# A change to a kernel

A Trainium2 kernel in Tile for eight cores. Each change is traced through the code before it is run; then its result is given, and at the end why.

## The inputs

From the reference program:

~~~python
D_MODEL = 2048
BATCH = 1
SEQ = 256
DEPTH = 2
HEAD_DIM = 64
EPS = 1e-6
NEG = -1e30
A_WIDTH = D_MODEL // 2
A_BLOCKS = 16
A_BLOCK = A_WIDTH // A_BLOCKS
CONV_WIDTH = 4
RG_C = 8.0
B_HEADS = (D_MODEL // 2) // HEAD_DIM
B_WIDTH = B_HEADS * HEAD_DIM
DILATION_PAIRS = ((128, 1), (512, 4), (2048, 16))
EVEN_IN = 2 * A_WIDTH + 3 * B_WIDTH
EVEN_MIX = A_WIDTH + B_WIDTH
C_HEADS = D_MODEL // (2 * HEAD_DIM)
C_QK = HEAD_DIM
C_V = 2 * HEAD_DIM
ODD_IN = C_HEADS * (4 * C_QK + C_V)
ODD_MIX = C_HEADS * C_V
Q_BLOCK = 128
ROPE_THETA = 500000.0
ROT_DIM = HEAD_DIM // 4
D_FF = -(-8 * D_MODEL // (3 * 256)) * 256
N_EVEN = (DEPTH + 1) // 2
N_ODD = DEPTH // 2
kernel_name = "hybrid_rglru_dilated_diffattn_encoder"
~~~

The reference program's inputs, by name, type and shape, before any split over the cores:

~~~text
x: bfloat16 [1, 256, 2048]
norm_mix_pre: bfloat16 [2, 2048]
norm_mix_post: bfloat16 [2, 2048]
norm_ffn_pre: bfloat16 [2, 2048]
norm_ffn_post: bfloat16 [2, 2048]
ev_w_in: bfloat16 [1, 2048, 5120]
ev_conv_w: bfloat16 [1, 4, 1024]
ev_conv_b: bfloat16 [1, 1024]
ev_w_r: bfloat16 [1, 2, 16, 64, 64]
ev_b_r: bfloat16 [1, 2, 1024]
ev_w_i: bfloat16 [1, 2, 16, 64, 64]
ev_b_i: bfloat16 [1, 2, 1024]
ev_lam: bfloat16 [1, 2, 1024]
ev_w_out: bfloat16 [1, 2048, 2048]
od_w_in: bfloat16 [1, 2048, 6144]
od_lam_q1: bfloat16 [1, 64]
od_lam_k1: bfloat16 [1, 64]
od_lam_q2: bfloat16 [1, 64]
od_lam_k2: bfloat16 [1, 64]
od_subln: bfloat16 [1, 128]
od_w_out: bfloat16 [1, 2048, 2048]
ffn_w_gate: bfloat16 [2, 2048, 5632]
ffn_w_up: bfloat16 [2, 2048, 5632]
ffn_w_down: bfloat16 [2, 5632, 2048]
~~~

## The kernel

This version passes the check below. Parts that the changes do not touch are left out, as marked.

~~~python
import math
import ml_dtypes
import numpy as np
import concourse.bass as bass
from concourse import mybir
BF = mybir.dt.bfloat16
F32 = mybir.dt.float32
ACT = mybir.ActivationFunctionType
OP = mybir.AluOpType
AX = mybir.AxisListType
GROUPS = [list(range(8))]
ALL = ("core_a", "core_b", "hbm")
SYNC = mybir.DependencyInfo(mybir.DependencyClass.Sync, mybir.DependencyReason.DATA)
LAM_INIT = 0.8 - 0.6 * math.exp(-0.3)
EPS = 1e-6
def input_shard_spec():
    return {
        "ev_conv_w": (None, None, ALL),
        "ev_conv_b": (None, ALL),
        "ev_w_r": (None, None, ALL, None, None),
        "ev_b_r": (None, None, ALL),
        "ev_w_i": (None, None, ALL, None, None),
# ... lines 23 to 37 left out
    def tiles(m):
        return m.reshape(2, 128, 256).transpose(1, 0, 2).reshape(128, 512)
# ... lines 40 to 56 left out
class Weaver:
    def __init__(self):
        self.t = 0.0
        self.marks = {}
        self.side = []
    def mark(self, name):
        self.marks[name] = self.t
    def add(self, gen, delay=0.0):
        self.side.append([self.t + delay, gen])
    def _step(self, s):
        try:
            v = next(s[1])
        except StopIteration:
            self.side.remove(s)
            return
        s[0] = v if isinstance(v, str) else self.t + v
    def _ready(self, s):
        if isinstance(s[0], str):
            if s[0] not in self.marks:
                return math.inf
            s[0] = self.t
        return s[0]
    def poll(self):
        while True:
            best = min(self.side, key=self._ready, default=None)
            if best is None or self._ready(best) > self.t:
                return
            self._step(best)
    def run(self, main):
        for v in main:
            if isinstance(v, str):
                self.until(v)
            elif isinstance(v, tuple):
                self.advance(v[0])
            else:
                self.t += v
                self.poll()
    def advance(self, t):
        while self.side and min(self._ready(s) for s in self.side) <= t:
            self.t = max(self.t, min(self._ready(s) for s in self.side))
            self.poll()
        self.t = max(self.t, t)
    def until(self, name):
        while name not in self.marks:
            nxt = min(self._ready(s) for s in self.side)
            self.t = max(self.t, nxt)
            self.poll()
    def drain(self):
        while self.side:
            self.t = max(self.t, min(self._ready(s) for s in self.side))
            self.poll()
def kernel(tc, ins, outs):
# ... lines 109 to 114 left out
    E = mybir.EngineType
    with tc.sbuf_pool(name="wts", bufs=1) as wp, tc.sbuf_pool(name="cst", bufs=1) as cp, \
            tc.sbuf_pool(name="act", bufs=1) as ap_, tc.psum_pool(name="ps", bufs=1) as pp, \
            tc.manual_schedule(engines={E.PE, E.Activation, E.DVE, E.SP, E.Pool}):
        def T(shape, dt=BF, name=None, tag=None, bufs=1):
            return ap_.tile(shape, dt, name=name, tag=tag or name, bufs=bufs)
        def acc(name="acc", dt=F32):
            return pp.tile([128, 512 if dt == F32 else 1024], dt, name=name, tag="acc", bufs=3)
        def gu(name="gu", dt=F32):
            return pp.tile([128, 512 if dt == F32 else 1024], dt, name=name, tag="gu", bufs=3)
        def small(name="sm", dt=F32):
            return pp.tile([128, 512 if dt == F32 else 1024], dt, name=name, tag="sm", bufs=2)
        V, S, PE, PO = nc.vector, nc.scalar, nc.tensor, nc.gpsimd
        W = Weaver()
        chain = []
        M = {}
        hold = []
        def load(dst, src, depth=3):
            i = nc.sync.dma_start(out=dst, in_=src)
            if len(chain) >= depth:
                tc.add_manual_dep(i.ins, chain[-depth].name, SYNC, reason="pace")
            while hold:
                tc.add_manual_dep(i.ins, hold.pop().name, SYNC, reason="exchange first")
            chain.append(i.ins)
            return i
        ones = cp.tile([128, 128], BF, name="ones")
        V.memset(ones[:], 1.0)
        zeros = cp.tile([128, 128], BF, name="zeros")
        V.memset(zeros[:], 0.0)
        wri = cp.tile([128, 4, 128], BF, name="wri")
        V.memset(wri[:], 0.0)
        x = ins["x"]
        xh = []
        for h in range(2):
            t = T([128, 2048], name=f"x{h}", tag="part", bufs=2)
            nc.sync.dma_start(out=t[:], in_=x[0, h * 128:(h + 1) * 128, :])
            xh.append(t)
        prm = cp.tile([16, 128], BF, name="prm")
        lamt = cp.tile([128, 2], BF, name="lamt")
        first = cp.tile([128, 768], BF, name="first")
        prm2 = cp.tile([16, 128], BF, name="prm2")
        nc.scalar.dma_start(out=prm[0:16], in_=ins["norm_mix_pre"][0].rearrange("(k p) -> k p", p=128))
        with nc.allow_non_contiguous_dma(reason="small parameters"):
            nc.scalar.dma_start(out=lamt[:], in_=bass.AP(ins["ev_lam"], 0, [[1, 128], [128, 2]]), allow_slow_non_contiguous=True)
        for lo, n, src in ((0, 4, ins["ev_conv_w"][0]), (4, 1, ins["ev_conv_b"][:, :]),
                           (5, 2, ins["ev_b_r"][0]), (7, 2, ins["ev_b_i"][0])):
            nc.gpsimd.dma_start(out=prm2[lo:lo + n], in_=src)
        nc.sync.dma_start(out=first[:], in_=first_d[:, :])
        ident, rot, cosT, sinT = first[:, 0:128], first[:, 128:256], first[:, 256:512], first[:, 512:768]
        pid = nc.sync.partition_id()
        win0 = ins["ev_w_in"][0].rearrange("(k p) n -> p k n", p=128)
        wa = wp.tile([128, 2, 16, 128], BF, name="wa", tag="wi", bufs=3)
        wb = wp.tile([128, 2, 16, 128], BF, name="wb", tag="wi", bufs=3)
        wc = wp.tile([128, 2, 16, 128], BF, name="wc", tag="wi", bufs=3)
        wxr, wq, wk, wv, wg = wa[:, 0], wa[:, 1], wb[:, 0], wb[:, 1], wc[:, 0]
        def wload(dst, o):
            load(dst, win0[:, :, bass.ds(pid * 128 + o, 128)])
        wload(wxr, 1024)
        for g, key in enumerate(("ev_w_r", "ev_w_i")):
            for b in range(2):
                nc.sync.dma_start(out=wri[b * 64:(b + 1) * 64, g * 2:g * 2 + 2, b * 64:(b + 1) * 64],
                                  in_=ins[key][0, :, b].rearrange("d e f -> e d f"))
        for dst, o in ((wq, 2048), (wk, 3072)):
            wload(dst, o)
        masks = cp.tile([128, 1024], BF, name="masks")
        nc.sync.dma_start(out=masks[:], in_=masks_d[:, :])
        for dst, o in ((wg, 0), (wv, 4096)):
            wload(dst, o)
        wo0 = wp.tile([128, 2, 2048], BF, name="wo0", tag="wo")
        for j in range(2):
            load(wo0[:, j], ins["ev_w_out"][0, bass.ds(pid * 128 + 1024 * j, 128), :])
        xres = []
        for h in range(2):
            t = T([128, 256], BF, name=f"xres{h}")
            nc.sync.dma_start(out=t[:], in_=x[0, bass.ds(pid * 16 + 128 * h, 16), :].rearrange("p (f n) -> (p f) n", f=8))
            xres.append(t)
        group = cp.tile([128, 128], F32, name="group")
        nc.sync.dma_start(out=group[:], in_=group_d[:, :])
        gain = {}
        def gload(nm, l, eng):
            t = cp.tile([128, 256], BF, name=f"{nm}{l}")
            eng.dma_start(out=t[:], in_=bass.AP(ins[nm], l * 2048, [[0, 16], [256, 8], [1, 256]]))
            gain[nm, l] = t
        gload("norm_mix_post", 0, nc.sync)
        gload("norm_ffn_pre", 0, nc.sync)
        ffnw = {}
        d5 = wp.tile([128, 2048], BF, name="d5")
        PO.memset(d5[64:128], 0.0)
        def load_ffn(l):
            g = ins["ffn_w_gate"][l].rearrange("(k p) n -> p k n", p=128)
            u = ins["ffn_w_up"][l].rearrange("(k p) n -> p k n", p=128)
            G, U, D = [], [], []
            ffnw[l] = G, U, D
            for q in range(4):
                for lst, src, nm in ((G, g, "g"), (U, u, "u")):
                    t = wp.tile([128, 4, 704], BF, name=f"{nm}{q}_{l}", tag=f"{nm}{q}")
                    lst.append(t)
                    for k in range(2):
                        load(t[:, 2 * k:2 * k + 2], src[:, q * 4 + 2 * k:q * 4 + 2 * k + 2, :])
                        yield
            for q in range(6):
                n = 128 if q < 5 else 64
                t = wp.tile([128, 2048], BF, name=f"d{q}_{l}", tag=f"d{q}") if q < 5 else d5
                load(t[0:n], ins["ffn_w_down"][l, q * 128:q * 128 + n, :])
                D.append(t)
                yield
        def take(gen, n):
            for _ in range(n):
                next(gen, None)
        ffn0 = load_ffn(0)
        take(ffn0, 6)
        hid5 = [T([128, 128], name=f"hid5{h}") for h in range(2)]
        for h in range(2):
            PO.memset(hid5[h][:], 0.0)
        epsc = cp.tile([128, 4], F32, name="epsc")
        V.memset(epsc[:], 0.0)
        V.memset(epsc[:, 0:1], EPS)
        V.memset(epsc[:, 3:4], EPS)
        mhalf = cp.tile([128, 2], F32, name="mhalf")
        V.memset(mhalf[:], -0.5)
        xrp = T([128, 260], name="xrp")
        V.memset(xrp[:], 0.0)
        va0 = T([128, 2, 2, 64], name="va0")
        vaug = T([128, 2, 2, 128], name="vaug")
        def rstd(dst, ms, n=1):
            PO.tensor_tensor(dst, ms, mhalf[:, 0:n], OP.pow)
        def spin(n):
            if not n:
                return
            ps = small("spin")
            for _ in range(n):
                PE.matmul(ps[:, 0:128], ones[:], ones[:], start=True, stop=True)
        h0T = T([128, 16, 256], name="h0T")
        root = 2048.0 ** -0.5
        par = cp.tile([128, 32], F32, name="par")
        gT, cwT, cbT = par[:, 0:16], par[:, 16:20], par[:, 20:21]
        sp = cp.tile([128, 2], F32, name="sp")
        warm = cp.tile([128, 2], F32, name="warm")
        S.activation(warm[:], ones[:, 0:2], ACT.Softplus)
        onef = cp.tile([128, 1], F32, name="onef")
        PO.memset(onef[:], 1.0)
        r0 = []
        for h in range(2):
            ss = T([128, 2], F32, name=f"ss0{h}")
            junk = T([128, 1024], name="junk", tag="aa")
            junk2 = T([128, 1024], name="junkv", tag="uu")
            S.activation(junk[:], xh[h][:, 0:1024], ACT.Square, scale=root, accum_out=ss[:, 0:1])
            V.scalar_tensor_tensor(junk2[:], xh[h][:, 1024:2048], 1.0 / 2048, xh[h][:, 1024:2048], OP.mult, OP.mult,
                                   accum_out=ss[:, 1:2])
            ms = T([128, 1], F32, name=f"ms0{h}")
            V.tensor_scalar(ms[:], ss[:, 0:1], ss[:, 1:2], EPS, OP.add, OP.add)
            r = T([128, 1], F32, name=f"r0{h}")
            rstd(r[:], ms[:])
            r0.append(r)
        V.tensor_scalar(xh[0][:], xh[0][:], r0[0][:], None, OP.mult)
        spin(68)
        pt = small("prmT", BF)
        PE.transpose(pt[:, 0:16], prm[0:16], ident[0:16, 0:16])
        V.tensor_scalar(xh[1][:], xh[1][:], r0[1][:], None, OP.mult)
        V.tensor_copy(par[:, 0:16], pt[:, 0:16])
        S.activation(sp[:], lamt[:], ACT.Softplus, scale=-1.0)
        S.activation(warm[:], sp[:], ACT.Tanh)
        for q in range(2):
            for h in range(2):
                pt = acc("pt0", BF)
                for j in range(8):
                    PE.transpose(pt[:, j * 128:(j + 1) * 128], xh[h][:, (q * 8 + j) * 128:(q * 8 + j + 1) * 128], ident)
                src = pt[:].rearrange("p (a b) -> p a b", a=8)
                na = 3 + q
                for j in range(na):
                    S.mul(h0T[:, q * 8 + j, h * 128:(h + 1) * 128], src[:, j], gT[:, q * 8 + j:q * 8 + j + 1])
                V.tensor_tensor(h0T[:, q * 8 + na:q * 8 + 8, h * 128:(h + 1) * 128], src[:, na:8],
                                gT[:, q * 8 + na:q * 8 + 8].unsqueeze(2).to_broadcast([128, 8 - na, 128]), OP.mult)
            if not q:
                pt = small("prmT", BF)
                PE.transpose(pt[:, 0:9], prm2[0:9], ident[0:9, 0:9])
                V.tensor_copy(par[:, 16:25], pt[:, 0:9])
        convd = cp.tile([128, 4, 128], BF, name="convd")
        for k in range(4):
            PO.tensor_scalar(convd[:, k], ident, cwT[:, k:k + 1], None, OP.mult)
        sp4 = cp.tile([128, 2], F32, name="sp4")
        V.tensor_scalar(sp4[:], sp[:], 4.0, None, OP.mult)
        spn4 = cp.tile([128, 2], F32, name="spn4")
        V.tensor_scalar(spn4[:], sp[:], -4.0, None, OP.mult)
        brh = cp.tile([128, 4], F32, name="brh")
        PO.tensor_scalar(brh[:], par[:, 21:25], 0.5, None, OP.mult)
        def rope(dst, raw, ps, csl, n):
            t1 = T([128, 512], BF, name="rope1", bufs=2)
            t2 = T([128, 512], BF, name="rope2", bufs=2)
            a1 = t1[:, 0:raw.shape[1] * n].rearrange("p (a b) -> p a b", b=n)
            a2 = t2[:, 0:raw.shape[1] * n].rearrange("p (a b) -> p a b", b=n)
            cb = cosT[:, csl].unsqueeze(1).to_broadcast([128, raw.shape[1], n])
            sb = sinT[:, csl].unsqueeze(1).to_broadcast([128, raw.shape[1], n])
            V.tensor_tensor(a1, raw, cb, OP.mult)
            V.tensor_tensor(a2, ps, sb, OP.mult)
            V.tensor_tensor(dst, a1, a2, OP.add)
        def a2a(part, tag, half):
            recv = T([128, 8, 256], name=f"rcv_{tag}", tag=f"rcv{half}")
            with tc.collective(replica_groups=GROUPS, shared_outs=[recv[:]], sems=1, stream=f"a2a{half}") as cc:
                (sem,) = cc.sems
                inc = cc.remote_dma_broadcast_einops(recv[:], part[:], remote_sem=sem,
                                                     rearrange="R (S p) (f n) -> S (p f) R n", sizes=dict(f=8, S=8))
                cc.wait_inc(sem, inc, acquire=[recv[:]])
            return recv
        def gather(src, dst, half):
            with tc.collective(replica_groups=GROUPS, shared_outs=[dst], sems=1, stream=f"ag{half}") as cc:
                (sem,) = cc.sems
                inc = cc.remote_dma_broadcast_einops(dst, src, remote_sem=sem, repeat="R p f -> S p R f")
                cc.wait_inc(sem, inc, acquire=[dst])
        def project(half, lhs, w, scale, tag, got, need=None, bank=acc, mid=None):
            part = T([128, 2048], name=f"part_{tag}", tag="part", bufs=2)
            last = len(lhs) - 1
            pss = [bank(), bank()]
            def mm(n, i):
                PE.matmul(pss[n % 2][:], lhs[i], w[i][:, n * 512:(n + 1) * 512], start=i == 0, stop=i == last)
            def evac(n):
                dst = part[:, n * 512:(n + 1) * 512]
                if n % 2 or mid and n:
                    M["part", tag] = S.mul(dst, pss[n % 2][:], scale).ins
                else:
                    V.tensor_scalar(dst, pss[n % 2][:], scale, None, OP.mult)
            for n in range(2):
                for i in range(last):
                    mm(n, i)
                yield 0.263 * last
            if need:
                yield need
            for n in range(2):
                mm(n, last)
                evac(n)
            W.mark(f"pj0_{tag}")
            yield 0.53
            if mid:
                yield mid
            pss[0] = bank()
            for i in range(last + 1):
                mm(2, i)
            evac(2)
            yield 0.263 * (last + 1)
            for c in range(1536, 2048, 256):
                ps = bank()
                for i in range(last + 1):
                    PE.matmul(ps[:, 0:256], lhs[i], w[i][:, c:c + 256], start=i == 0, stop=i == last)
                if c == 1536 or mid:
                    M["part", tag] = S.mul(part[:, c:c + 256], ps[:, 0:256], scale).ins
                else:
                    M["part", tag] = V.tensor_scalar(part[:, c:c + 256], ps[:, 0:256], scale, None, OP.mult).ins
                yield 0.132 * (last + 1)
            W.mark(f"pj_{tag}")
            if mid:
                yield "r1_f00"
            got["recv"] = a2a(part, tag, half)
        own = {}
        def selfstat(half, src):
            st = T([128, 4], F32, name=f"stat{half}", bufs=2)
            junk = T([128, 256], name="junk2", tag="junk2", bufs=2)
            S.activation(junk[:], src, ACT.Square, accum_out=st[:, 3:4])
            own[half] = st
        def norm_chain(got, half, gpost, gpre, tag, layout, start=3.2, last=False, exposed=(0, 0, 0), after=None, hidden=False):
            slack = 1.5 if after else 1.15 if hidden and not last else 1.0
            calm = tag in ("f11", "m10")
            if after:
                yield after
            yield start
            recv = got["recv"]
            xr_, st = xres[half], own[half]
            n = 1 if last else 4
            if not last:
                ug = T([128, 256], F32, name="ug")
                xg = T([128, 256], F32, name="xg", bufs=2)
                V.tensor_tensor(xg[:], xr_[:], gpre[:], OP.mult)
            ps = small("smc")
            if hidden:
                s2 = T([128, 2, 256], F32, name="rsum", tag="aa")
# ... lines 389 to 418 left out
            yield 1.1 * slack
            ps2 = small("stc")
            PE.matmul(ps2[:, 0:n], group[:], st[:, 0:n], start=True, stop=True)
            W.mark(f"stc_{tag}")
# ... lines 423 to 458 left out
            if calm:
                both = small("ptc", BF)
                pts = [both[:, 0:128], both[:, 128:256]]
            else:
                pts = [small("ptc", BF)[:, 0:128], acc("ptc", BF)[:, 0:128]]
            for j in range(2):
                PE.transpose(pts[j], hb[:, j * 128:(j + 1) * 128], ident)
# ... lines 466 to 479 left out
            gather(hl[:], hT[:], half)
            got["hT"] = hT
            M["xn", tag] = V.scalar_tensor_tensor(xn[:], u[:], r1[:], xr_[:], OP.mult, OP.add).ins
            xres[half] = xn
# ... lines 484 to 486 left out
        def glu(hid, g, u, lst, m):
            a = len(lst)
            th = T([128, 2, 128], F32, name="th", bufs=2)
            w1 = T([128, 2, 128], F32, name="w1", bufs=2)
            S.activation(th[0:m, 0:a], g, ACT.Tanh, scale=0.5)
            V.scalar_tensor_tensor(w1[0:m, 0:a], th[0:m, 0:a], 1.0, g, OP.add, OP.mult)
            for j, i in enumerate(lst):
                V.tensor_tensor(hid[i][0:m], w1[0:m, j], u[:, j], OP.mult)
        def ffn_up(half, got, w, tag, inside=None):
            yield tag
            G, U, D = w
            hT = got["hT"]
            hv = hT[:].rearrange("n r (k t) -> n r k t", k=16)
            hid = [T([128, 128], name=f"hid{i}", bufs=2) for i in range(5)] + [hid5[half]]
            got["hid"] = hid
            def up(ps, col, src, i):
                for k in range(16):
                    PE.matmul(ps[:, col * 128:(col + 1) * 128], src[k // 4][:, k % 4, i * 128:(i + 1) * 128],
                              hv[:, :, k, :], start=k == 0, stop=k == 15)
                    if k % 4 == 3:
                        yield 0.264
            for pair in ((0, 1), (2, 3)):
                ps = gu()
                for j, i in enumerate(pair):
                    yield from up(ps, 2 * j, G, i)
                    yield from up(ps, 2 * j + 1, U, i)
                v = ps[:].rearrange("p (a g t) -> p a g t", a=2, g=2)
                glu(hid, v[:, :, 0], v[:, :, 1], pair, 128)
                if inside is not None and not pair[0]:
                    yield from inside
            ps = gu()
            for k in range(16):
                for o, src in ((0, G), (64, U)):
                    PE.matmul(ps[o:o + 64, 256:384], src[k // 4][:, k % 4, 640:704], hv[:, :, k, :], start=k == 0, stop=k == 15)
                if k % 4 == 3:
                    yield 0.264
            glu(hid, ps[0:64, 256:384].unsqueeze(1), ps[64:128, 256:384].unsqueeze(1), (5,), 64)
            ps = gu()
            yield from up(ps, 0, G, 4)
            yield from up(ps, 1, U, 4)
            glu(hid, ps[:, 0:128].unsqueeze(1), ps[:, 128:256].unsqueeze(1), (4,), 128)
        def ffn_up_early(half, got, w, tag):
            yield tag
            G, U, D = w
            hv = got["hT"][:].rearrange("n r (k t) -> n r k t", k=16)
            hid = [T([128, 128], name=f"hid{i}", bufs=2) for i in range(5)] + [hid5[half]]
            got["hid"] = hid
            pss = [gu() for _ in range(3)]
            for ps in pss:
                PE.matmul(ps[:], zeros[:], first[:, 0:512], start=True, stop=False)
            for q in range(4):
                for i in (0, 1, 2, 3, 5, 4):
                    ps = pss[i // 2]
                    for kk in range(4):
                        k = 4 * q + kk
                        se = dict(start=False, stop=False)
                        rhs = hv[:, :, k, :]
                        if i == 5:
                            for o, src in ((0, G), (64, U)):
                                PE.matmul(ps[o:o + 64, 256:384], src[q][:, kk, 640:704], rhs, **se)
                        else:
                            PE.matmul(ps[:, (i % 2) * 256:(i % 2) * 256 + 128], G[q][:, kk, i * 128:(i + 1) * 128], rhs, **se)
                    if i != 5:
                        for kk in range(4):
                            k = 4 * q + kk
                            PE.matmul(ps[:, (i % 2) * 256 + 128:(i % 2) * 256 + 256], U[q][:, kk, i * 128:(i + 1) * 128],
                                      hv[:, :, k, :], start=False, stop=k == 15 and i in (1, 3, 4))
                    yield 0.53
                    if q == 3 and i in (1, 3):
                        v = ps[:].rearrange("p (a g t) -> p a g t", a=2, g=2)
                        glu(hid, v[:, :, 0], v[:, :, 1], (i - 1, i), 128)
            ps = pss[2]
            glu(hid, ps[0:64, 256:384].unsqueeze(1), ps[64:128, 256:384].unsqueeze(1), (5,), 64)
            glu(hid, ps[:, 0:128].unsqueeze(1), ps[:, 128:256].unsqueeze(1), (4,), 128)
        def ffn_down(half, got, w, tag):
            hid = got["hid"]
            D = w[2]
            order = (0, 1, 2, 3, 5, 4)
            lhs = [hid[i][:] for i in order]
            yield from project(half, lhs, [D[i][:] for i in order], 0.5, tag, got)
        def colproj(ps, w):
            for k in range(16):
                PE.matmul(ps, w[:, k, :], h0T[:, k, :], start=k == 0, stop=k == 15)
                if k % 2 == 1:
                    yield 0.264
        def diag(dst, negm):
            V.tensor_scalar(dst, ident, negm, None, OP.mult)
        def main0():
            yield (10.8,)
            ps = gu()
            yield from colproj(ps[:, 0:256], wxr)
            V.tensor_copy(xrp[:, 2:258], ps[:, 0:256])
            W.mark("xr")
            for j, w in enumerate((wq, wk)):
                yield (12.0 + 2.9 * j,)
                ps = gu()
                yield from colproj(ps[:, 0:256], w)
                M["z", j] = ps
                W.mark(f"z{j}")
            yield (17.2,)
            ps = gu()
            yield from colproj(ps[:, 0:256], wg)
            M["gate"] = ps
            W.mark("gate")
            yield (20.0,)
            ps = gu()
            for h in range(2):
                for k in range(16):
                    PE.matmul(ps[:, h * 128:(h + 1) * 128], h0T[:, k, h * 128:(h + 1) * 128], wv[:, k, :], start=k == 0, stop=k == 15)
                    if k % 4 == 3:
                        yield 0.264
            S.copy(va0[:, :, :, 0:64], ps[:, 0:256].rearrange("p (a b c) -> p a b c", a=2, b=2))
            W.mark("v")
            yield "pT00"
        def rglru():
            yield "xr"
            yield 0.65
            pc = acc()
            for k in range(4):
                PE.matmul(pc[:, 0:256], convd[:, k], xrp[:, k:k + 256], start=k == 0, stop=k == 3)
            xc = T([128, 256], F32, name="xc")
            xcb = T([128, 256], name="xcb")
            S.activation(xcb[:], pc[:, 0:256], ACT.Identity, bias=cbT)
            V.tensor_scalar(xc[:], pc[:, 0:256], cbT, None, OP.add)
            yield 0.9
            tri = T([128, 4, 256], F32, name="tri")
            aa = T([128, 2, 256], F32, name="aa")
            tl = T([128, 2, 256], F32, name="tl")
            a2 = T([128, 2, 256], F32, name="a2", tag="px1", bufs=2)
            uu = T([128, 2, 256], F32, name="uu")
            pgs = []
            for g in range(2):
                pg = acc()
                for d in range(2):
                    PE.matmul(pg[:, d * 256:(d + 1) * 256], wri[:, g * 2 + d], xcb[:], start=True, stop=True)
                pgs.append(pg)
            def gate_tanh(g, d):
                S.activation(tri[:, g * 2 + d], pgs[g][:, d * 256:(d + 1) * 256], ACT.Tanh, scale=0.5,
                             bias=brh[:, g * 2 + d:g * 2 + d + 1])
            for d in range(2):
                gate_tanh(0, d)
            for d in range(2):
                S.activation(aa[:, d], tri[:, d], ACT.Exp, scale=spn4[:, d:d + 1], bias=spn4[:, d:d + 1])
                S.activation(tl[:, d], tri[:, d], ACT.Tanh, scale=sp4[:, d:d + 1], bias=sp4[:, d:d + 1])
                PO.tensor_tensor(a2[:, d], aa[:, d], aa[:, d], OP.mult)
            for d in range(2):
                gate_tanh(1, d)
            yield 2.5
            for d in range(2):
                V.scalar_tensor_tensor(a2[:, d], a2[:, d], 1.0, tl[:, d], OP.add, OP.mult)
            S.activation(tl[:], a2[:], ACT.Sqrt)
            S.activation(warm[:], sp[:], ACT.Tanh)
            PO.tensor_scalar(tri[:, 3], tri[:, 3], 1.0, None, OP.add)
            PO.tensor_tensor(uu[:, 1], tri[:, 3], xc[:], OP.mult)
            V.scalar_tensor_tensor(uu[:, 0], tri[:, 2], 1.0, xc[:], OP.add, OP.mult)
            yield "gate"
            gt = M["gate"][:, 0:256]
            g2 = T([128, 256], F32, name="g2")
            M["g2"] = g2
            S.activation(g2[:], gt, ACT.Square, scale=math.sqrt(0.044715))
            W.mark("sq")
            yield "nm0"
            for d in range(2):
                V.scalar_tensor_tensor(uu[:, d], uu[:, d], 0.5, tl[:, d], OP.mult, OP.mult)
            hs = T([128, 2, 256], F32, name="hs", tag="px1", bufs=2)
            V.tensor_tensor_scan(hs[:, 0], aa[:, 0], uu[:, 0], 0.0, OP.mult, OP.add)
            V.scalar_tensor_tensor(g2[:], g2[:], 1.0, gt, OP.add, OP.mult)
            yield "pe0"
            S.activation(g2[:], g2[:], ACT.Tanh, scale=math.sqrt(2.0 / math.pi))
            V.tensor_tensor_scan(hs[:, 1, ::-1], aa[:, 1, ::-1], uu[:, 1, ::-1], 0.0, OP.mult, OP.add)
            W.mark("hs1")
            yield "nm1"
            V.scalar_tensor_tensor(g2[:], g2[:], 1.0, gt, OP.add, OP.mult)
            hsum = T([128, 256], F32, name="hsum")
            V.tensor_tensor(hsum[:], hs[:, 0], hs[:, 1], OP.add)
            M["hsum"] = hsum
            W.mark("hsum")
        def ropes0():
            for j in range(2):
                yield f"z{j}"
                raw = T([128, 1, 256], name="qkraw", bufs=2)
                V.tensor_scalar(raw[:, 0], M["z", j][:, 0:256], 1.0 if j else 0.125, None, OP.mult)
                yield 0.6
                pr = acc()
                PE.matmul(pr[:, 0:256], rot, raw[:, 0], start=True, stop=True)
                dst = T([128, 1, 256], name=f"qk{j}")
                rope(dst[:], raw[:], pr[:, 0:256].unsqueeze(1), slice(0, 256), 256)
                M["qk", j] = dst[:, 0]
                yield 1.2
            W.mark("qk")
        ybT = T([128, 256], name="ybT")
        def attn0():
            yield "z1"
            yield 1.4
            rows = [slice(n * 64, (n + 1) * 64) for n in range(2)]
            negm = T([128, 4], F32, name="negm")
            den = T([128, 4], F32, name="den0")
            rd = T([128, 4], F32, name="rd0")
            M["rd0"], M["den0"] = rd, den
            nat = [acc("nat") for _ in range(2)]
            for ps in nat:
                PE.matmul(ps[:], ident, masks[:, 0:512], start=True, stop=False)
                PE.matmul(ps[:], ident, masks[:, 512:1024], start=False, stop=False)
            W.t += 1.05
            yield "qk"
            qT, kT = M["qk", 0], M["qk", 1]
            for q in range(2):
                for n in range(2):
                    PE.matmul(nat[n][:, q * 256:(q + 1) * 256], qT[rows[n], q * 128:(q + 1) * 128], kT[rows[n], :], start=False, stop=q == 1)
            W.t += 0.3
            yield 0.2
            for q in range(2):
                pe_ = T([128, 2, 256], name=f"pe{q}", tag="att1", bufs=2)
                M["pe", q] = pe_
                if q:
                    yield "hs1"
                for n in range(2):
                    e = 2 * q + n
                    V.tensor_reduce(negm[:, e:e + 1], nat[n][:, q * 256:(q + 1) * 256], AX.X, OP.max, negate=True)
                W.mark(f"nm{q}")
                yield "pT00" if q else "sq"
                for n in range(2):
                    e = 2 * q + n
                    S.activation(pe_[:, n], nat[n][:, q * 256:(q + 1) * 256], ACT.Exp, bias=negm[:, e:e + 1], accum_out=den[:, e:e + 1])
                    yield 0.35
                W.mark(f"pe{q}")
        def pv0(h):
            yield f"pe{h}"
            yield "pv00" if h else "v"
            hsl = slice(h * 128, (h + 1) * 128)
            pe_, rd = M["pe", h], M["rd0"]
            pt = small("pT", BF)
            for n in range(2):
                for k in range(2):
                    PE.transpose(pt[:, (2 * n + k) * 128:(2 * n + k + 1) * 128], pe_[:, n, k * 128:(k + 1) * 128], ident)
            pT = T([128, 4, 128], name=f"pT{h}", tag="attT1", bufs=2)
            S.copy(pT[:], pt[:, 0:512].rearrange("p (a b) -> p a b", a=4))
            W.mark(f"pT0{h}")
            yield 0.7
            yield "pv00" if h else "v"
            if not h:
                yield 0.05
            po = gu("po") if h else acc()
            for n in range(2):
                for k in range(2):
                    PE.matmul(po[:, n * 64:n * 64 + 64], pT[:, 2 * n + k], va0[:, k, n, 0:64], start=k == 0, stop=k == 1)
            if not h:
                spin(4)
            y = T([128, 2, 64], name="y0", bufs=2)
            V.reciprocal(rd[:, 2 * h:2 * h + 2], M["den0"][:, 2 * h:2 * h + 2])
            V.tensor_tensor(y[:], po[:, 0:128].rearrange("p (a b) -> p a b", a=2),
                            rd[:, 2 * h:2 * h + 2].unsqueeze(2).to_broadcast([128, 2, 64]), OP.mult)
            W.mark(f"pv0{h}")
            yield 0.5 if h else 0.8
            if h:
                yield "yb0"
            pt = gu("pty", BF) if h else acc("pty", BF)
            PE.transpose(pt[:, 0:128], y[:].rearrange("p a b -> p (a b)"), ident)
            if not h:
                spin(4)
            S.copy(ybT[:, hsl], pt[:, 0:128])
            W.mark(f"yb{h}")
        yaT = T([128, 256], name="yaT")
        def gelu0():
            yield "hsum"
            for h in range(2):
                hsl = slice(h * 128, (h + 1) * 128)
                V.scalar_tensor_tensor(yaT[:, hsl], M["hsum"][:, hsl], 0.5, M["g2"][:, hsl], OP.mult, OP.mult)
                W.mark(f"ya{h}")
        W.add(rglru())
        W.add(ropes0())
        W.add(attn0())
        W.add(pv0(0))
        W.add(pv0(1))
        W.add(gelu0())
        W.run(main0())
        got = [{}, {}]
        for h in range(2):
            hsl = slice(h * 128, (h + 1) * 128)
            W.until(f"ya{h}")
            W.run(project(h, [yaT[:, hsl], ybT[:, hsl]], [wo0[:, 0], wo0[:, 1]], 1.0, f"o0{h}", got[h], f"yb{h}"))
            if not h:
                hold.append(M["part", "o00"])
                take(ffn0, 3)
            selfstat(h, xres[h][:])
            W.add(norm_chain(got[h], h, gain["norm_mix_post", 0], gain["norm_ffn_pre", 0], f"f0{h}", "kt", 0.1 if h else 3.3, exposed=(0, 0, 0) if h else (14, 30, 28), after="f00" if h else None, hidden=bool(h)))
        W.until("f00")
        hold.append(M["xn", "f00"])
        take(ffn0, 9)
        def down_inside():
            yield from ffn_down(0, got[0], ffnw[0], "d00")
            hold.append(M["part", "d00"])
            for j in range(2):
                load(wo1[:, j], ins["od_w_out"][0, j * 128:(j + 1) * 128, :])
            W.add(norm_chain(got[0], 0, gain["norm_ffn_post", 0], gain["norm_mix_pre", 1], "m10", "tk"))
        W.run(ffn_up_early(0, got[0], ffnw[0], "f00"))
        W.until("f01")
        hold.append(M["hl", "f01"])
        take(ffn0, 4)
        for nm, l in (("norm_ffn_post", 0), ("norm_mix_pre", 1), ("norm_mix_post", 1), ("norm_ffn_pre", 1), ("norm_ffn_post", 1)):
            gload(nm, l, nc.sync)
        lq = cp.tile([128, 4, 64], BF, name="lq")
        for j, key in enumerate(("od_lam_q1", "od_lam_k1", "od_lam_q2", "od_lam_k2")):
            nc.sync.dma_start(out=lq[:, j, :], in_=ins[key][0, :].partition_broadcast(128))
        subl = cp.tile([128, 1], BF, name="subl")
        with nc.allow_non_contiguous_dma(reason="small parameters"):
            nc.sync.dma_start(out=subl[:], in_=bass.AP(ins["od_subln"], 0, [[1, 128], [128, 1]]), allow_slow_non_contiguous=True)
        w1 = ins["od_w_in"][0].rearrange("(k p) n -> p k n", p=128)
        wi1 = []
        for j in range(3):
            t = wp.tile([128, 16, 256], BF, name=f"wi1{j}", tag="wi", bufs=3)
            for q in range(4):
                load(t[:, q * 4:(q + 1) * 4], w1[:, q * 4:(q + 1) * 4, bass.ds(pid * 256 + 2048 * j, 256)])
            wi1.append(t)
        wo1 = wp.tile([128, 2, 2048], BF, name="wo1", tag="wo")
        ffn1 = load_ffn(1)
        W.run(ffn_up(1, got[1], ffnw[0], "f01", down_inside()))
        take(ffn1, 2)
        W.run(ffn_down(1, got[1], ffnw[0], "d01"))
        hold.append(M["part", "d01"])
        take(ffn1, 3)
        W.add(norm_chain(got[1], 1, gain["norm_ffn_post", 0], gain["norm_mix_pre", 1], "m11", "tk", 2.6, exposed=(0, 0, 24)))
        lqp = cp.tile([128, 2, 64], F32, name="lqp")
        V.tensor_tensor(lqp[:, 0], lq[:, 0], lq[:, 1], OP.mult)
        V.tensor_tensor(lqp[:, 1], lq[:, 2], lq[:, 3], OP.mult)
        lsum = cp.tile([128, 2], F32, name="lsum")
        V.reduce_sum(lsum[:], lqp[:], axis=AX.X)
        lexp = cp.tile([128, 2], F32, name="lexp")
        S.activation(lexp[:], lsum[:], ACT.Exp)
        nlam = cp.tile([128, 1], F32, name="nlam")
        V.scalar_tensor_tensor(nlam[:], lexp[:, 1:2], -LAM_INIT, lexp[:, 0:1], OP.add, OP.subtract)
        sublf = cp.tile([128, 1], F32, name="sublf")
        V.tensor_scalar(sublf[:], subl[:], 1.0 - LAM_INIT, None, OP.mult)
        qk1 = T([128, 4, 256], name="qk1")
        def inproj1(h):
            yield f"m1{h}"
            hv = got[h]["hT"][:].rearrange("n r (t k) -> n (r t) k", k=16)
            hsl = slice(h * 128, (h + 1) * 128)
            def cols(pair):
                ps = gu()
                for i, c in enumerate(pair):
                    for k in range(16):
                        PE.matmul(ps[:, i * 128:(i + 1) * 128], wi1[c // 2][:, k, (c % 2) * 128:(c % 2 + 1) * 128], hv[:, :, k],
                                  start=k == 0, stop=k == 15)
                        if k % 4 == 3:
                            yield 0.264
                M["z1", h, pair[0]] = ps
                W.mark(f"z1{h}{pair[0]}")
            yield from cols((2, 3))
            psv = gu()
            for k in range(16):
                PE.matmul(psv[:, 0:256], hv[:, :, k], wi1[2][:, k, :], start=k == 0, stop=k == 15)
                if k % 2 == 1:
                    yield 0.264
            S.copy(vaug[:, h, :, 0:128], psv[:, 0:256].rearrange("p (a b) -> p a b", a=2))
            W.mark(f"v1{h}")
            yield from cols((0, 1))
        def ropes1(h):
            hsl = slice(h * 128, (h + 1) * 128)
            for c in (2, 0):
                yield f"z1{h}{c}"
                if not h and not c:
                    yield "m11"
                    yield 0.4
                if h and not c:
                    yield "mo10"
                raw = T([128, 2, 128], name="qkraw1", bufs=2)
                S.mul(raw[:], M["z1", h, c][:, 0:256].rearrange("p (a b) -> p a b", a=2), 1.0 if c else 0.125)
                yield 0.45
                pr = acc()
                PE.matmul(pr[:, 0:256], rot, raw[:].rearrange("p a b -> p (a b)"), start=True, stop=True)
                rope(qk1[:, c:c + 2, hsl], raw[:], pr[:, 0:256].rearrange("p (a b) -> p a b", a=2), hsl, 128)
                yield 0.3 if h and not c else 1.2
                W.mark(f"r1{h}{c}")
        yT1 = T([128, 2, 256], name="yT1")
        def attn1(h):
            hsl = slice(h * 128, (h + 1) * 128)
            rows = [slice(j * 64, (j + 1) * 64) for j in range(2)]
            yield "r112"
            yield f"r1{h}0"
            if h:
                yield "pty10"
            nat = [acc("nat") for _ in range(2)]
            for c in range(2):
                for j in range(2):
                    PE.matmul(nat[j][:, c * 256:(c + 1) * 256], qk1[rows[j], c, hsl], qk1[rows[j], 2 + c, :], start=True, stop=True)
            W.t += 0.3
            if h:
                spin(3)
            else:
                yield 0.2
            nm = T([128, 4], F32, name="nm1", bufs=2)
            den = T([128, 4], F32, name="den1", bufs=2)
            rat = T([128, 2], F32, name="rat1", bufs=2)
# ... lines 881 to 886 left out
            def expo(c, j):
                e = 2 * j + c
                S.activation(px[:, c, j], nat[j][:, c * 256:(c + 1) * 256], ACT.Exp, bias=nm[:, e:e + 1], accum_out=den[:, e:e + 1])
            def ratio(c):
                V.reciprocal(rat[:, c:c + 1], den[:, 2 + c:3 + c])
                V.scalar_tensor_tensor(rat[:, c:c + 1], den[:, c:c + 1], nlam[:], rat[:, c:c + 1], OP.mult, OP.mult)
            def combine(c):
                V.scalar_tensor_tensor(att[:, c], px[:, c, 1], rat[:, c:c + 1], px[:, c, 0], OP.mult, OP.add)
            pts = [None, None]
            pvs = [None, None]
            def turn(c):
                pts[c] = small("attT", BF)
                for _ in range(0 if h else 7):
                    PE.transpose(pts[c][:, 512:640], ident, ident)
                for k in range(2):
                    PE.transpose(pts[c][:, k * 128:(k + 1) * 128], att[:, c, k * 128:(k + 1) * 128], ident)
                S.copy(attT[:, c], pts[c][:, 0:256])
            def pv(c):
                pvs[c] = gu("pv")
                for k in range(2):
                    PE.matmul(pvs[c][:, 0:128], attT[:, c, k * 128:(k + 1) * 128], vaug[:, k, c, 0:128], start=k == 0, stop=k == 1)
                if not h:
                    spin(4 if c else 9)
                junk = T([128, 256], name="junk2", tag="junk2", bufs=2)
                S.activation(junk[:, 0:128], pvs[c][:, 0:128], ACT.Square, accum_out=so[:, c:c + 1])
# ... lines 912 to 956 left out
            yield "hl_f10" if h else 0.3
            pt = acc("pty", BF)
            for c in range(2):
                PE.transpose(pt[:, c * 128:(c + 1) * 128], y1[:, c], ident)
            W.mark(f"pty1{h}")
            V.tensor_scalar(yT1[:, :, hsl], pt[:, 0:256].rearrange("p (a b) -> p a b", a=2), sublf[:], None, OP.mult)
            yield 0.4
            W.mark(f"y1{h}")
# ... lines 965 to 967 left out
        W.add(attn1(1))
        W.run(inproj1(0))
        W.until("m11")
        hold.append(M["smc", "m11"])
        take(ffn1, 2)
        hold.append(M["hl", "m11"])
        take(ffn1, 13)
        W.run(inproj1(1))
        def outproj1(h):
            hsl = slice(h * 128, (h + 1) * 128)
            W.until(f"y1{h}")
            W.run(project(h, [yT1[:, 0, hsl], yT1[:, 1, hsl]], [wo1[:, 0], wo1[:, 1]], 1.0, f"o1{h}", got[h], bank=acc if h else gu,))
            W.mark(f"pj{h}")
            W.add(norm_chain(got[h], h, gain["norm_mix_post", 1], gain["norm_ffn_pre", 1], f"f1{h}", "kt", 2.0 if h else 2.2, hidden=bool(h),
                             exposed=(0, 0, 0) if h else (6, 29, 0)))
        outproj1(0)
        hold.append(M["part", "o10"])
        take(ffn1, 2)
        W.until("f10")
        outproj1(1)
        for h in range(2):
            W.run(ffn_up(h, got[h], ffnw[1], f"f1{h}"))
            W.run(ffn_down(h, got[h], ffnw[1], f"d1{h}"))
            W.add(norm_chain(got[h], h, gain["norm_ffn_post", 1], None, f"z{h}", None, last=True, hidden=not h))
        spin(42)
        W.drain()
~~~

## The check

Each version is built for the chip and then run in the instruction-level simulator with its race detector on. The run must end, and the outputs must be finite and agree with the reference within bounds. A version can fail by a data race, a semaphore race, a deadlock, NaN or inf, wrong values, a read of memory that it has not written, or a refusal by the build. The simulator fills memory that was never written with NaN and refuses most reads of bytes that still belong to an earlier tile. Tile gives a tile its slot at its first write; tiles of one tag take their slots in the order in which the code first writes them, while other ready work may be reordered; a deadlock over slots is found when the kernel is built. The race detector takes semaphore waits and drains, with what follows from them, as order. Queue order serves between TensorE's matmuls and transposes, except in the row-tile case below; on another engine it does not order a compute instruction's write after an earlier compute instruction's read, whatever the distance. It also counts as data races, when nothing orders them, two engines on one PSUM bank and 32-partition quadrant, reads included; two matmuls from different row tiles of one tiling mode into one bank and quadrant; and two Pool instructions in which different Q7 cores both read or both write the same 16 partitions, the cores being counted from each operand's start partition. A wait on an engine's compute instruction covers its earlier compute instructions. Most reads of SBUF or PSUM bytes last written under another tensor's name are refused, padding included.

## Change 1, to the kernel above

~~~diff
--- before.py
+++ after.py
@@ -222,7 +222,7 @@
             for _ in range(n):
                 next(gen, None)
         ffn0 = load_ffn(0)
-        take(ffn0, 6)
+        take(ffn0, 4)
         hid5 = [T([128, 128], name=f"hid5{h}") for h in range(2)]
         for h in range(2):
             PO.memset(hid5[h][:], 0.0)
@@ -597,7 +597,7 @@
                         yield 0.264
             S.copy(va0[:, :, :, 0:64], ps[:, 0:256].rearrange("p (a b c) -> p a b c", a=2, b=2))
             W.mark("v")
-            yield "pT00"
+            yield "pv00"
         def rglru():
             yield "xr"
             yield 0.65
@@ -655,7 +655,6 @@
             S.activation(g2[:], g2[:], ACT.Tanh, scale=math.sqrt(2.0 / math.pi))
             V.tensor_tensor_scan(hs[:, 1, ::-1], aa[:, 1, ::-1], uu[:, 1, ::-1], 0.0, OP.mult, OP.add)
             W.mark("hs1")
-            yield "nm1"
             V.scalar_tensor_tensor(g2[:], g2[:], 1.0, gt, OP.add, OP.mult)
             hsum = T([128, 256], F32, name="hsum")
             V.tensor_tensor(hsum[:], hs[:, 0], hs[:, 1], OP.add)
@@ -699,12 +698,12 @@
                 pe_ = T([128, 2, 256], name=f"pe{q}", tag="att1", bufs=2)
                 M["pe", q] = pe_
                 if q:
-                    yield "hs1"
+                    yield "pv00"
                 for n in range(2):
                     e = 2 * q + n
                     V.tensor_reduce(negm[:, e:e + 1], nat[n][:, q * 256:(q + 1) * 256], AX.X, OP.max, negate=True)
                 W.mark(f"nm{q}")
-                yield "pT00" if q else "sq"
+                yield "yb0" if q else "sq"
                 for n in range(2):
                     e = 2 * q + n
                     S.activation(pe_[:, n], nat[n][:, q * 256:(q + 1) * 256], ACT.Exp, bias=negm[:, e:e + 1], accum_out=den[:, e:e + 1])
@@ -712,7 +711,7 @@
                 W.mark(f"pe{q}")
         def pv0(h):
             yield f"pe{h}"
-            yield "pv00" if h else "v"
+            yield "pj_o00" if h else "v"
             hsl = slice(h * 128, (h + 1) * 128)
             pe_, rd = M["pe", h], M["rd0"]
             pt = small("pT", BF)
@@ -723,9 +722,8 @@
             S.copy(pT[:], pt[:, 0:512].rearrange("p (a b) -> p a b", a=4))
             W.mark(f"pT0{h}")
             yield 0.7
-            yield "pv00" if h else "v"
             if not h:
-                yield 0.05
+                yield "ya0"
             po = gu("po") if h else acc()
             for n in range(2):
                 for k in range(2):
@@ -740,7 +738,7 @@
             yield 0.5 if h else 0.8
             if h:
                 yield "yb0"
-            pt = gu("pty", BF) if h else acc("pty", BF)
+            pt = gu("pty", BF) if h else small("pty", BF)
             PE.transpose(pt[:, 0:128], y[:].rearrange("p a b -> p (a b)"), ident)
             if not h:
                 spin(4)
@@ -750,6 +748,8 @@
         def gelu0():
             yield "hsum"
             for h in range(2):
+                if h:
+                    yield "nm1"
                 hsl = slice(h * 128, (h + 1) * 128)
                 V.scalar_tensor_tensor(yaT[:, hsl], M["hsum"][:, hsl], 0.5, M["g2"][:, hsl], OP.mult, OP.mult)
                 W.mark(f"ya{h}")
@@ -764,15 +764,15 @@
         for h in range(2):
             hsl = slice(h * 128, (h + 1) * 128)
             W.until(f"ya{h}")
-            W.run(project(h, [yaT[:, hsl], ybT[:, hsl]], [wo0[:, 0], wo0[:, 1]], 1.0, f"o0{h}", got[h], f"yb{h}"))
+            W.run(project(h, [yaT[:, hsl], ybT[:, hsl]], [wo0[:, 0], wo0[:, 1]], 1.0, f"o0{h}", got[h], f"yb{h}", bank=acc if h else gu))
             if not h:
                 hold.append(M["part", "o00"])
-                take(ffn0, 3)
+                take(ffn0, 4)
             selfstat(h, xres[h][:])
             W.add(norm_chain(got[h], h, gain["norm_mix_post", 0], gain["norm_ffn_pre", 0], f"f0{h}", "kt", 0.1 if h else 3.3, exposed=(0, 0, 0) if h else (14, 30, 28), after="f00" if h else None, hidden=bool(h)))
         W.until("f00")
         hold.append(M["xn", "f00"])
-        take(ffn0, 9)
+        take(ffn0, 10)
         def down_inside():
             yield from ffn_down(0, got[0], ffnw[0], "d00")
             hold.append(M["part", "d00"])
~~~

### Trace

1. The diff, hunk by hunk.
 - `take(ffn0, 6)` becomes 4: two fewer early weight DMAs on SP.
 - `main0` ends on "pv00", not "pT00".
 - `rglru` drops `yield "nm1"` before the last `g2` product (reads `gate`, a gu bank).
 - `attn0` q=1: the reduces wait for "pv00", the Exps for "yb0"; the two `nat` acc banks are held longer.
 - `pv0`: h=1 starts at "pj_o00"; h=0 waits for "ya0" before `po`; "pty" of h=0 moves from acc to small.
 - `gelu0`: h=1 waits for "nm1".
 - `project` o00 uses gu, o01 acc; the takes become 4 and 10.

2. Weight loads. `load_ffn` yields 4·2·2 = 16 times for G and U and 6 for D: 22. Old takes were 6+3+9+4 = 22; new ones are 4+4+10+4 = 22. By `ffn_up_early(0, ...)`, 18 loads have been issued in both versions, so all 16 G/U loads exist, plus d0 and d1. The remaining four D loads come after "f01", before `down_inside`. No tile is read before its load is written into the program.

3. Can SP block on a hold? `hold.append(M["part", "o00"])` now precedes load 5 instead of load 7. What o00 needs from SP (`wo0` and `masks` among it) is issued earlier than load 5. The wait's producer is the last evacuation, `V.tensor_scalar(part[:, c:c + 256], ...)`, which depends on none of the later loads. The xn hold now falls on load 9 instead of 10; xn of f00 needs a gain and the `a2a` exchange, and FFN weights are not among its printed operands. No cycle there.

4. Do the marks form a cycle? Following each:
 - pe0 needs sq and nm0; sq needs gate; nm0 needs qk. None needs a later mark.
 - `rglru` passes "pe0", marks hs1, then hsum in the same step.
 - ya0 needs hsum only.
 - `pv0(0)`: pe0, v, pT00, then ya0, then pv00, and 0.8 later yb0.
 - nm1 needs pv00; ya1 needs nm1; the q=1 Exps need yb0, giving pe1.
 - `pv0(1)`: pe1 and "pj_o00", which `project(0)` marks before its `a2a`; project(0) itself needs yb0 only.
 - project(1) needs ya1 and yb1; yb1 follows from `pv0(1)`.
 An acyclic chain. The old chain through pT00 and hs1 has no remaining waiter in the printed lines.

5. Could `until` reach `math.inf` and step a waiting generator by mistake? During until "pv00" the generator `pv0(0)` has a finite time (0.7, then ya0 already marked). During until "yb0" it has 0.8. During until "yb1", `pv0(1)` holds 0.7 or 0.5. Some finite entry is present each time.

6. Rough times. xr ends near 12.9, z0 15.0, z1 17.1, gate 19.3, pe0 about 20, v about 22.1. So hsum and ya0 come before v is done, and `po` of h=0 follows pT00 by 0.7.

7. acc, three slots. The four "pt0" take 0,1,2,0; pc 1; pg0 2, pg1 0; pr0 1; pr1 2; nat0 0, nat1 1; `po` of h=0 takes 2, freed by the second rope. "pty" no longer takes acc, so nothing requests nat's slots until project(1) or the f00 chain. Are nat's last readers in the program before project(1)'s `bank()` writes slot 0? The q=1 Exps are issued at yb0 and 0.35 later. After yb0, project(0) spends 0.53 + 0.526 + 0.264 + 0.264 ≈ 1.58, so both Exps are issued inside it. The matmul that takes slot 0 waits on an earlier ACT instruction.

8. gu, three slots. xr 0, z0 1, z1 2, gate 0, v 1. project(0) then writes pss0 in 2 and pss1 in 0. Slot 0 requires gate's last reader, `V.scalar_tensor_tensor(g2[:], g2[:], 1.0, gt, ...)`. With "nm1" removed this is issued right after hs1, before hsum, hence before ya0 and before project(0). Had "nm1" stayed, ya0→pv00→nm1 would have closed a loop; its removal is what opens it. pss n=2 takes 1 (v, read by `S.copy`), the two column halves 2 and 0, then `po` 1 and "pty" 2 for h=1. `ffn_up_early` takes its three gu tiles later, after yb1. Each predecessor's reader is issued first.

9. small, two slots. For h=0: pT, spin, pty, spin, alternating. pty reuses pT's slot after `S.copy(pT[:], ...)`; the second spin reuses the first's, which has no reader. The second spin leaves pty's slot alone, so `S.copy(ybT[:, hsl], pt[:, 0:128])` still finds it. If pT of h=1 takes pty's slot, it does so after that copy. The BF tile is 1024 × 2 = 2 KiB, one bank, and the transpose output matches dtype BF as before.

10. PSUM collisions. Reduces for q=1 (VectorE) and Exps for q=0 (ScalarE) touch one nat bank. Do they still have an order? They access the same tile, and Tile serialises two engines within a bank of one tensor; the Exps come first, at pe0. The same holds for gate's Square before the V products. nat's accumulation bits: the PSUM page of the Trainium skill says a `first_mm` clears its own bank only, and during nat's longer life nothing else is placed in those two banks.

11. Data halves. project(0) reads `yaT[:, 0:128]` and `ybT[:, 0:128]`, both written by then. `yaT[:, 128:256]` is written at ya1, after nm1, and project(1) begins with `W.until("ya1")`. The den columns 0:2 are read by the reciprocal of h=0, and the q=1 Exps write columns 2:4, so the two touch different columns. pe0 and pe1 use two "att1" slots, so neither displaces the other.

12. Left-out lines of `norm_chain` may use acc and small; they are not guessed at. Unless the tag is calm, the printed "ptc" lines ask for one small and one acc, and each project evacuates a bank in the step that writes its last matmul.

13. Weighing: no fault found. The riskiest new access is project(0)'s second gu bank reusing gate's slot, closed because gate's last read is issued before hsum and so before ya0; next is nat held past yb0, closed by moving pty to small and o00 to gu. The forecast is that the version passes, with some doubt left for the unseen chain lines.

Verdict before the run: it passes the check (chance of passing: 88 in 100).

### Result

The version passed the check.

## Why change 1 passed

A near version deadlocked:

~~~text
concourse.bass_interp.DeadlockException: Deadlock detected!
Tile acc_568 (needed by I-570, InstMatmult from kernel.py::329) is waiting for a slot of tag 'acc' (without tag= or offset=, a tile's tag is its name) of pool 'ps' (bufs=3); all of that tag's slots are held by acc_567, nat_476, nat_477.
If the tiles on a line above must be live at the same time, raise bufs= for their tag or give some of them another tag.
Core 0, ins I-572, InstMatmult from kernel.py::742 deadlocked waiting for instruction I-570, InstMatmult from kernel.py::329 to start in instruction I-572
[cut]
~~~

From that version to this one:

~~~diff
--- before.py
+++ after.py
@@ -739,5 +739,5 @@
             if h:
                 yield "yb0"
-            pt = gu("pty", BF) if h else acc("pty", BF)
+            pt = gu("pty", BF) if h else small("pty", BF)
             PE.transpose(pt[:, 0:128], y[:].rearrange("p a b -> p (a b)"), ident)
             if not h:
@@ -765,5 +765,5 @@
             hsl = slice(h * 128, (h + 1) * 128)
             W.until(f"ya{h}")
-            W.run(project(h, [yaT[:, hsl], ybT[:, hsl]], [wo0[:, 0], wo0[:, 1]], 1.0, f"o0{h}", got[h], f"yb{h}"))
+            W.run(project(h, [yaT[:, hsl], ybT[:, hsl]], [wo0[:, 0], wo0[:, 1]], 1.0, f"o0{h}", got[h], f"yb{h}", bank=acc if h else gu))
             if not h:
                 hold.append(M["part", "o00"])
~~~

The tightest place is the pair of `nat` tiles. Change 1 makes the second Exps wait on `yield "yb0" if q else "sq"`, so two of the three "acc" slots stay held until h=0's "pty" transpose and `S.copy(ybT[:, hsl], pt[:, 0:128])` are done. Meanwhile `project(0)` starts at "pv00", 0.8 earlier, and issues its `i == 0` matmuls for n = 0 and 1, so it needs two banks at once.

The near version took them from acc: acc_567 got the last slot and acc_568 had to wait for a `nat`. Its message lists exactly acc_567, nat_476 and nat_477 as holders, and I-572 waits for I-570 to start. I-572, from line 742, is the "pty" transpose, the fourth line of the hunk that starts at 739: it stands behind I-570 in TensorE order, the copy needs it, the Exps come after that copy on ScalarE, and only they free `nat`.

`bank=acc if h else gu` breaks the loop, since the first matmuls now reuse z1's and gate's gu slots, whose readers are issued earlier. `small("pty", BF)` removes the other acc request between pv00 and yb0; either line alone was not run. The deciding rule is Tile's, that a tile holds its slot until its readers and writers finish, here with each engine's order fixed by `tc.manual_schedule`; the count of three slots for the tag "acc" is in the code and the message.

On a chip. No chip run of this version is shown, and a pass in the simulator leaves that open.

The trace in hindsight. The forecast was right. Steps 7 and 8 decided it: no acc request reaches `nat` before the Exps, and the gu predecessors' readers are issued first. Step 13 names the two lines by which the near version differs, though it ranks the gate slot above `nat`.

Step 6 is false: "gate 19.3", "pe0 about 20" and "v about 22.1" omit `W.t += 1.05` and `W.t += 0.3`, which fall inside gate's projection. Gate ends near 20.7, pe0 near 22.0 and v near 22.8. The order used, pe0 and ya0 before v, still holds.

Step 12 left `norm_chain`'s hidden lines open; the pass settles that doubt for this build only.

To carry over. When a change makes a tile's last reader wait for a later product, count the slots of its tag against every tile that TensorE takes before that product, and follow the queue order from the waiting matmul back to that reader.
